# A change to a kernel

A Trainium2 kernel in Tile. Each change is traced through the code before it is run; then its result is given, and at the end why.

## The inputs

From the reference program:

~~~python
D_MODEL = 1024
BATCH = 1
SEQ = 256
DEPTH = 2
POOL_WINDOWS = (2, 4, 8, 16)
N_POOL_GROUPS = len(POOL_WINDOWS)
POOL_WIDTH = D_MODEL // 2
POOL_GROUP = POOL_WIDTH // N_POOL_GROUPS
RET_HEADS = 4
RET_QK_DIM = 64
RET_V_DIM = 128
RET_WIDTH = RET_HEADS * RET_V_DIM
RET_CHUNK = 128
ROPE_BASE = 10000.0
AB_SPLITS = (POOL_WIDTH,
             POOL_WIDTH + RET_HEADS * RET_QK_DIM,
             POOL_WIDTH + 2 * RET_HEADS * RET_QK_DIM,
             POOL_WIDTH + 2 * RET_HEADS * RET_QK_DIM + RET_WIDTH)
AB_IN = POOL_WIDTH + 2 * RET_HEADS * RET_QK_DIM + 2 * RET_WIDTH
AB_OUT_IN = POOL_WIDTH + RET_WIDTH
HGRN_HEADS = 8
HGRN_EXPAND = 128
HGRN_FDIM = HGRN_HEADS * HGRN_EXPAND
HGRN_V_DIM = D_MODEL // HGRN_HEADS
HGRN_CHUNK = 32
C_SPLITS = (HGRN_FDIM, 2 * HGRN_FDIM, 2 * HGRN_FDIM + D_MODEL)
C_IN = 2 * HGRN_FDIM + 2 * D_MODEL
PEER_HEADS = 8
PEER_NKEYS = 128
PEER_EXPERTS = PEER_NKEYS * PEER_NKEYS
PEER_KEY_DIM = 256
PEER_HALF = PEER_KEY_DIM // 2
def setup_inputs(seed=0):
    out = dict(first_inputs(seed))
    for name, value in second_inputs(seed + 1).items():
        if name != "x":
            out[name + "_2"] = value
    return out
def setup_inputs(seed=0):
    import zlib
    import numpy as np
    out = dict(_drawn_inputs(seed))
    spreads = {}
    factors = {'pool_scale': 3.306, 'ret_norm_g': 3.698, 'hgrn_norm_g': 4.118}
    for name, (base, spread) in spreads.items():
        noise = np.random.default_rng([zlib.crc32(name.encode()), seed]).standard_normal(out[name].shape)
        drawn = base * np.exp(spread * noise) if base else spread * noise
        out[name] = jnp.asarray(drawn.astype(out[name].dtype))
    for name, factor in factors.items():
        out[name] = (out[name] * factor).astype(out[name].dtype)
    return out
~~~

## The kernel

This version passes the check below. Parts that the changes do not touch are left out, as marked.

~~~python
import math
from contextlib import ExitStack
import numpy as np
import concourse.bass as bass
import concourse.tile as tile
from concourse import mybir
from concourse.masks import make_identity
from concourse._compat import with_exitstack
F32 = mybir.dt.float32
F32R = mybir.dt.float32r
F16 = mybir.dt.float16
U32 = mybir.dt.uint32
AF = mybir.ActivationFunctionType
ALU = mybir.AluOpType
AX = mybir.AxisListType.X
P = 128
T = 256
NT = 2
D = 1024
KT = D // P
META = 16
L = META + T
NCHUNK = 64
HEADS = 8
TOPK = 16
ALPHA = 4 ** 0.25
LN_EPS = 1e-5
EPS = 1e-6
LOWEST = -3.0e38
TG = 8
GSCALE = 1024.0
URGENT = 400
POOL_EVERY = 3
TAIL = 3
BG_TOP = 1250
BG_GATE = 1250
class Kern:
    def __init__(self, ctx, tc, a):
        self.tc, self.nc, self.a = tc, tc.nc, a
        pool = lambda name, bufs, **kw: ctx.enter_context(tc.tile_pool(name=name, bufs=bufs, **kw))
        self.const = pool("const", 1)
        self.slots = pool("slots", 4)
        self.ring = pool("ring", 2)
        self.xt = pool("xt", 1)
        self.res = pool("res", 1)
        self.ohp = pool("ohp", 2)
        self.small = pool("small", 2)
        self.dram = pool("dram", 2, space=bass.MemoryType.DRAM)
        self.pacc = pool("pacc", 2, space=bass.MemoryType.PSUM)
        self.pmm = pool("pmm", 4, space=bass.MemoryType.PSUM)
        self.queue = []
        nc = self.nc
        self.ident = self.const.tile([P, P], F32, name="ident")
        make_identity(nc, self.ident)
        self.eps_ln = self.const.tile([P, 1], F32, name="eps_ln")
        nc.vector.memset(self.eps_ln, LN_EPS)
        self.eps_rms = self.const.tile([P, 1], F32, name="eps_rms")
        nc.vector.memset(self.eps_rms, EPS)
    def tables(self):
        nc = self.nc
        self.iota_exp = self.const.tile([P, P, TG], F16, name="iota_exp")
        self.iota16 = self.const.tile([P, TOPK], F32, name="iota16")
        nc.gpsimd.dma_start(out=self.iota16, in_=self.a["c_iota"][0:TOPK].partition_broadcast(P))
        ior = self.small.tile([P, P], F32, name="ior", bufs=1)
        nc.gpsimd.dma_start(out=ior, in_=self.a["c_iota"].partition_broadcast(P))
        nc.gpsimd.tensor_copy(self.iota_exp, ior.unsqueeze(2).to_broadcast([P, P, TG]))
    def mm(self):
        return self.pmm.tile([P, 512], F32, tag="mm", name="mm")
    def acc(self):
        return self.pacc.tile([P, 1024], F32, tag="acc", name="acc")
    def slot(self):
        return Carve(self.slots.tile([P, 8192], F32, tag="slot", name="slot"))
    def xsplit_tiles(self):
        xh = self.xt.tile([P, KT, L], F32R, tag="xh", name="xh")
        xl = self.xt.tile([P, KT, L], F32R, tag="xl", name="xl")
        return xh, xl
    def tick(self):
        for g in list(self.queue):
            if next(g, self) is self:
                self.queue.remove(g)
    def drain(self):
        while self.queue:
            self.tick()
    def paced(self, work, budget):
        credit = 0.0
        while True:
            credit += budget
            with self.tc.issue_after(self.last.ins):
                while credit > 0:
                    c = next(work, self)
                    if c is self:
                        return
                    if not c:
                        credit = 0.0
                        break
                    credit -= c
            yield
    def split(self, hi, lo, src, scale=None):
        nc = self.nc
        if scale is None:
            nc.scalar.copy(hi, src)
            return nc.vector.tensor_sub(lo, src, hi)
        else:
            nc.scalar.activation(hi, src, AF.Copy, scale=scale)
            return nc.vector.scalar_tensor_tensor(lo, src, scale, hi.bitcast(F32), op0=ALU.mult, op1=ALU.subtract)
    def feed(self, plan):
        self.pool_every = 0
        def pieces():
            n = 0
            for dram in plan:
                for c in range(dram.shape[0]):
                    r = self.ring.tile([P, 1024], F32, tag="raw", name="raw", bufs=4)
                    hi = self.ring.tile([P, 1024], F32R, tag="hi", name="hi", bufs=3)
                    lo = self.ring.tile([P, 1024], F32R, tag="lo", name="lo", bufs=3)
                    self.nc.sync.dma_start(out=r, in_=dram[c])
                    n += 1
                    if self.pool_every and n % self.pool_every == 0:
                        self.nc.scalar.copy(hi, r)
                        self.nc.gpsimd.tensor_sub(lo, r, hi)
                    else:
                        self.last = self.split(hi, lo, r)
                    yield hi, lo
        self.pieces = pieces()
        self.ahead = []
        self.look(2)
    def look(self, n, after=None):
        with ExitStack() as st:
            if after is not None:
                st.enter_context(self.tc.issue_after(after.ins))
            while len(self.ahead) < n:
                self.ahead.append(next(self.pieces, None))
    def wsplit(self, k=None):
        self.ahead.append(next(self.pieces, None))
        t = self.ahead.pop(0)
        return t if k is None else tuple(x.rearrange("p (k n) -> p k n", k=k) for x in t)
    def to_dmajor(self, xh, xl, src, off, rows, scale_cols=None):
        nc = self.nc
        n = src.shape[-1] // P
        per = min(512 // rows, n)
        last = None
        for k0 in range(0, n, per):
            ps = self.mm()
            m = min(per, n - k0)
            for i in range(m):
                k = k0 + i
                nc.tensor.transpose(ps[:, i * rows:(i + 1) * rows], src[:, k * P:(k + 1) * P],
                                    self.ident[:rows, :rows])
            if scale_cols is None:
                v = ps[:, :m * rows].rearrange("p (k t) -> p k t", k=m)
                last = self.split(xh[:, k0:k0 + m, off:off + rows], xl[:, k0:k0 + m, off:off + rows], v)
            else:
                for i in range(m):
                    k = k0 + i
                    last = self.split(xh[:, k, off:off + rows], xl[:, k, off:off + rows],
                                      ps[:, i * rows:(i + 1) * rows], scale=scale_cols[:, k:k + 1])
        return last
    def mm3(self, out, lhs, rhs, first, last):
        (ah, al), (bh, bl) = lhs, rhs
        nc = self.nc
        nc.tensor.matmul(out, ah, bh, start=first, stop=False)
        nc.tensor.matmul(out, ah, bl, start=False, stop=False)
        nc.tensor.matmul(out, al, bh, start=False, stop=last)
    def bcast_row(self, out, dram_row):
        self.nc.gpsimd.dma_start(out=out, in_=dram_row.partition_broadcast(P))
    def rstd(self, out, var, eps, scale=1.0):
        nc = self.nc
        nc.scalar.activation(out, var, AF.Sqrt, bias=eps[:out.shape[0]], scale=scale)
        nc.vector.reciprocal(out, out)
    def preload_sqrt(self):
        t = self.small.tile([P, 1], F32, name="warm")
        self.tc.keep_in_program_order(self.nc.scalar.activation(t, self.eps_ln, AF.Sqrt))
    def moments(self, src, rows=P):
        nc = self.nc
        st = self.small.tile([P, 2, 6], F32, name="st")
        for i in range(2):
            nc.vector.bn_stats(out=st[:rows, i], in_=src[:, i * 512:(i + 1) * 512])
        mv = self.small.tile([P, 2], F32, name="mv")
        nc.vector.bn_aggr(out=mv[:rows], in_=st[:rows].rearrange("p a b -> p (a b)"))
        return mv
    def layer_norm(self, h, pre, gb, x=None, then=None):
        nc = self.nc
        last = None
        with self.tc.high_priority(URGENT):
            for tb in range(NT):
                src = h[:, tb]
                st = self.small.tile([P, 2, 6], F32, name="st")
                for i in range(2):
                    e = slice(i * 512, (i + 1) * 512)
                    nc.vector.scalar_tensor_tensor(src[:, e], src[:, e], ALPHA, pre[tb][:, e],
                                                   op0=ALU.mult, op1=ALU.add)
                    nc.vector.bn_stats(out=st[:, i], in_=src[:, e])
                mv = self.small.tile([P, 2], F32, name="mv")
                nc.vector.bn_aggr(out=mv, in_=st.rearrange("p a b -> p (a b)"))
                rs = self.small.tile([P, 1], F32, name="rs")
                self.rstd(rs, mv[:, 1:2], self.eps_ln)
                for i in range(2):
                    e = slice(i * 512, (i + 1) * 512)
                    nc.vector.scalar_tensor_tensor(h[:, tb, e], src[:, e], mv[:, 0:1], gb[:, 0, e],
                                                   op0=ALU.subtract, op1=ALU.mult)
                    nc.vector.scalar_tensor_tensor(h[:, tb, e], h[:, tb, e], rs, gb[:, 1, e],
                                                   op0=ALU.mult, op1=ALU.add)
                    if x:
                        last = self.to_dmajor(x[0][:, 4 * i:], x[1][:, 4 * i:], h[:, tb, e], META + tb * P, P)
                if then:
                    last = then(tb)
        if last:
            self.look(2, last)
    def rms_norm(self, h, row, n, x, tb):
        nc = self.nc
        ss = self.small.tile([P, 2], F32, name="ss2")
        for i in range(2):
            e = slice(i * 512, (i + 1) * 512)
            nc.scalar.activation(n[:, tb, e], h[:, tb, e], AF.Square, accum_out=ss[:, i:i + 1])
        rs = self.small.tile([P, 1], F32, name="rs")
        nc.vector.tensor_add(rs, ss[:, 0:1], ss[:, 1:2])
        self.rstd(rs, rs, self.eps_rms, scale=1.0 / D)
        for i in range(2):
            e = slice(i * 512, (i + 1) * 512)
            nc.vector.scalar_tensor_tensor(n[:, tb, e], h[:, tb, e], rs, row[:, e], op0=ALU.mult, op1=ALU.mult)
            if x:
                last = self.to_dmajor(x[0][:, 4 * i:], x[1][:, 4 * i:], n[:, tb, e], META + tb * P, P)
        return last if x else None
    def rms_scale(self, src, rows=P):
        nc = self.nc
        mv = self.moments(src, rows)
        rs = self.small.tile([P, 1], F32, name="rs")
        nc.vector.scalar_tensor_tensor(rs[:rows], mv[:rows, 0:1], mv[:rows, 0:1], mv[:rows, 1:2],
                                       op0=ALU.mult, op1=ALU.add)
        self.rstd(rs[:rows], rs[:rows], self.eps_rms)
        return rs
    def load_rows(self, w, *rows):
        t = w.take([len(rows), D])
        for i, r in enumerate(rows):
            self.bcast_row(t[:, i], r)
        return t
    def spill(self, h):
        d = self.dram.tile([P, NT, D], F32, tag="h", name="hd")
        self.nc.gpsimd.dma_start(out=d, in_=h)
        return d
    def reload(self, w, d):
        h = w.take([NT, D])
        self.nc.gpsimd.dma_start(out=h, in_=d)
        return h
    def opening(self, groups):
        n = [len(g[1]) for g in groups]
        at = [0] * len(groups)
        for part in range(3):
            for i, (out, terms) in enumerate(groups):
                for a, b, p in terms:
                    if p == part:
                        self.nc.tensor.matmul(out, a, b, start=at[i] == 0, stop=at[i] == n[i] - 1)
                        at[i] += 1
    def first_tok(self, xh, xl):
# ... lines 254 to 256 left out
        for tb in range(NT):
            t = slice(META + tb * P, META + (tb + 1) * P)
            terms = []
            for k in range(KT):
                hi, lo = (w[:, k % 4] for w in ws[k // 4])
                terms += [(xh[:, k, t], hi, 0), (xl[:, k, t], hi, 1), (xh[:, k, t], lo, 2)]
            groups.append((ps[tb], terms))
        self.opening(groups)
        self.tick()
        self.tick()
        return ps
    def first_dm(self, xh, xl, off):
        groups = []
        for _ in range(2):
            hi, lo = self.wsplit(KT)
            terms = []
            for k in range(KT):
                terms += [(hi[:, k], xh[:, k, off:], 0), (hi[:, k], xl[:, k, off:], 1), (lo[:, k], xh[:, k, off:], 2)]
            groups.append((self.mm()[:, :L - off], terms))
        self.opening(groups)
        self.tick()
        self.tick()
        return [g[0] for g in groups]
    def proj_tok(self, xh, xl):
        ps = [self.mm()[:, :256] for _ in range(NT)]
        for kk in range(0, KT, 4):
            hi, lo = self.wsplit(4)
            for tb in range(NT):
                t = slice(META + tb * P, META + (tb + 1) * P)
                for i in range(4):
                    k = kk + i
                    self.mm3(ps[tb], (xh[:, k, t], xl[:, k, t]), (hi[:, i], lo[:, i]), k == 0, k == KT - 1)
            self.tick()
        return ps
    def proj_dm(self, xh, xl, off):
        hi, lo = self.wsplit(KT)
        ps = self.mm()[:, :L - off]
        for k in range(KT):
            self.mm3(ps, (hi[:, k], lo[:, k]), (xh[:, k, off:], xl[:, k, off:]), k == 0, k == KT - 1)
        self.tick()
        return ps
    def out_rows(self, n, y, accs, after=lambda k: None):
        def row(yk, w, tb, m, k):
            t, e = slice(tb * P, (tb + 1) * P), slice(m * 512, (m + 1) * 512)
            self.mm3(accs[tb][:, e], (yk[0][:, t], yk[1][:, t]), (w[0][:, e], w[1][:, e]), k == 0, k == n - 1)
        nxt = y(0)
        for k in range(n - TAIL):
            cur, nxt = nxt, y(k + 1)
            w = self.wsplit()
            for tb in range(NT):
                for m in range(2):
                    row(cur, w, tb, m, k)
            self.tick()
            after(k)
        ys = [nxt] + [y(k) for k in range(n - TAIL + 1, n)]
        self.look(TAIL)
        ws = [self.ahead.pop(0) for _ in range(TAIL)]
        for tb in range(NT):
            for m in range(2):
                for i in range(TAIL):
                    row(ys[i], ws[i], tb, m, n - TAIL + i)
    def peer(self, xh, xl, keys, late):
        nc = self.nc
        sc = self.slot()
        ks = self.slot()
        keysT = ks.take([HEADS, 2, P])
        nc.sync.dma_start(out=keysT, in_=keys)
        qsb = [ks.take([2, T]) for _ in range(2)]
        dec = ks.take([NT, 3, P])
        ku = ks.take([NT, 2, P]).bitcast(U32)
        it = ks.take([NT, HEADS * TOPK]).bitcast(F16).rearrange("p b (h i k) -> p b h i k", h=HEADS, i=2)
        eq = ks.take([NT, P * TOPK // 2]).bitcast(F16).rearrange("p b (s k) -> p b s k", k=TOPK)
        S = sc.take([HEADS, NT, 2, P])
        V = sc.take([NT, HEADS, 2, TOPK])
        I = sc.take([NT, HEADS, 2, TOPK]).bitcast(U32)
        best = sc.take([NT, HEADS, TOPK])
        pos = sc.take([NT, HEADS, TOPK]).bitcast(U32)
        work = sc.take([NT, 2, P])
        cand = sc.take([NT, TOPK, TOPK])
        trs = self.res.tile([P, 4, T], F16, tag="trs", name="trs")
        def top16(vals, idx, src, wk):
            n = 340 if src.shape[-1] > P else 210
            nc.vector.max(out=vals[:, 0:8], in_=src)
            yield n
            nc.vector.max_index(out=idx[:, 0:8], in_max=vals[:, 0:8], in_values=src)
            yield n
            nc.vector.match_replace(out=wk, in_to_replace=vals[:, 0:8], in_values=src, imm_value=LOWEST)
            yield n
            nc.vector.max(out=vals[:, 8:16], in_=wk)
            yield n
            nc.vector.max_index(out=idx[:, 8:16], in_max=vals[:, 8:16], in_values=wk)
            yield n
        def abreast(gens):
            while gens:
                for g in list(gens):
                    c = next(g, self)
                    if c is self:
                        gens.remove(g)
                    else:
                        yield c
        def retrieve(h):
            yield from abreast([top16(V[:, tb, h, p], I[:, tb, h, p], S[:, h, tb, p], work[:, tb, p])
                                for tb in range(NT) for p in range(2)])
            for tb in range(NT):
                nc.vector.tensor_add(cand[:, tb], V[:, tb, h, 0].unsqueeze(2).to_broadcast([P, TOPK, TOPK]),
                                     V[:, tb, h, 1].unsqueeze(1).to_broadcast([P, TOPK, TOPK]))
                yield 340
            yield from abreast([top16(best[:, tb, h], pos[:, tb, h], cand[:, tb].rearrange("p a b -> p (a b)"),
                                      work[:, tb].rearrange("p a b -> p (a b)")) for tb in range(NT)])
        def finish(tb):
            f, kt, eqt, itt = dec[:, tb], ku[:, tb], eq[:, tb], it[:, tb]
            g = f[:, 2].rearrange("p (h k) -> p h k", h=HEADS)
            sm = self.small.tile([P, HEADS, 1], F32, tag="sm", name="sm")
            nc.vector.tensor_sub(g, best[:, tb], best[:, tb, :, 0:1].to_broadcast([P, HEADS, TOPK]))
            nc.scalar.activation(g, g, AF.Exp)
            pf = pos[:, tb].rearrange("p h k -> p (h k)")
# ... lines 373 to 378 left out
            for p in range(2):
                e4 = eqt.rearrange("p (h s) k -> p h s k", h=HEADS)
                for i in range(2):
                    s = slice(i * 64, (i + 1) * 64)
                    nc.vector.tensor_tensor(eqt[:, s], f[:, p, s].unsqueeze(2).to_broadcast([P, 64, TOPK]),
                                            self.iota16.unsqueeze(1).to_broadcast([P, 64, TOPK]), op=ALU.is_equal)
                    yield 1150
                    hs = slice(i * 4, (i + 1) * 4)
                    nc.vector.tensor_tensor(e4[:, hs], e4[:, hs],
                                            itt[:, hs, p].unsqueeze(2).to_broadcast([P, 4, TOPK, TOPK]), op=ALU.mult)
                    yield 600
                    nc.vector.tensor_reduce(out=f[:, p, s].unsqueeze(2), in_=eqt[:, s], axis=AX, op=ALU.add)
                    yield 1150
            nc.vector.tensor_reduce(out=sm, in_=g, axis=AX, op=ALU.add)
            nc.vector.reciprocal(sm, sm)
            nc.vector.tensor_scalar_mul(sm, sm, GSCALE)
            nc.vector.tensor_mul(g, g, sm.to_broadcast([P, HEADS, TOPK]))
            yield 800
            yield 0
# ... lines 398 to 400 left out
            c = slice(tb * P, (tb + 1) * P)
            nc.scalar.copy(trs[:, 0:2, c], ps[:, :256].rearrange("p (i t) -> p i t", i=2))
            gt = ps[:, 256:384]
            nc.vector.tensor_copy(trs[:, 2, c], gt)
            nc.vector.tensor_sub(trs[:, 3, c], gt, trs[:, 2, c])
            yield 500
        ready = []
        def retrieval():
            for h in range(HEADS):
                while len(ready) <= h:
                    yield 0
                yield from retrieve(h)
            yield from abreast([finish(0), finish(1)])
        def similar(h, q):
            qs = qsb[h % 2]
            for i in range(2):
                nc.scalar.copy(qs[:, i], q[i])
            yield
            s = self.mm().rearrange("p (t i n) -> p t i n", t=NT, i=2)
            for tb in range(NT):
                for p in range(2):
                    nc.tensor.matmul(s[:, tb, p], qs[:, p, tb * P:(tb + 1) * P], keysT[:, h, p], start=True, stop=True)
            nc.scalar.copy(S[:, h], s)
            ready.append(h)
        def product():
            ps = self.mm().rearrange("p (i t) -> p i t", i=2)
            for i in range(2):
                hi, lo = self.wsplit(KT)
                for k in range(KT):
                    self.mm3(ps[:, i], (hi[:, k], lo[:, k]), (xh[:, k, META:], xl[:, k, META:]), k == 0, k == KT - 1)
                self.tick()
            return ps
        self.queue.append(self.paced(retrieval(), BG_TOP))
        for h in range(HEADS):
            if h == 0:
                q = self.first_dm(xh, xl, META)
            else:
                q = product()
                q = [q[:, 0], q[:, 1]]
            self.queue.append(similar(h, q))
        act = [None] * 4
        half = NCHUNK // 2
        def scores(c):
            q, j = divmod(2 * c, 32)
            if j == 0:
                act[q] = self.slot().take([32, T])
            ps = product()
            nc.scalar.activation(act[q][:, j:j + 2], ps, AF.Gelu)
        def onehots(hf, tg):
            ts = slice(tg * TG, (tg + 1) * TG)
            oh2 = self.ohp.tile([P, P, TG], F16, tag="oh2", name="oh2")
            oh1 = self.ohp.tile([P, 64, TG], F16, tag="oh1", name="oh1", bufs=1)
            nc.vector.tensor_tensor(oh1, self.iota_exp[:, hf * 64:(hf + 1) * 64],
                                    trs[:, 0, ts].unsqueeze(1).to_broadcast([P, 64, TG]), op=ALU.is_equal)
            nc.vector.tensor_tensor(oh2, self.iota_exp, trs[:, 1, ts].unsqueeze(1).to_broadcast([P, P, TG]),
                                    op=ALU.is_equal)
            gs = []
            for i in range(2):
                g = self.ohp.tile([P, 64, TG], F16, tag=f"g{i}", name="g")
                nc.vector.tensor_tensor(g, oh1, trs[:, 2 + i, ts].unsqueeze(1).to_broadcast([P, 64, TG]), op=ALU.mult)
                gs.append(g)
            return ts, oh2, gs
        def apply(hf, ts, oh2, gs):
            G = self.mm().rearrange("p (t j) -> p t j", t=TG)
            for t in range(TG):
                for i in range(2):
                    nc.tensor.matmul(G[:, t], oh2[:, :, t], gs[i][:, :, t], start=i == 0, stop=i == 1)
            for q in range(2):
                v = act[2 * hf + q][:, :, ts].rearrange("p j t -> p t j")
                nc.vector.scalar_tensor_tensor(v, G[:, :, q * 32:(q + 1) * 32], 1.0 / GSCALE, v,
                                               op0=ALU.mult, op1=ALU.mult)
        def gates(hf):
            last = None
            for tg in range(T // TG + 1):
                cur = onehots(hf, tg) if tg < T // TG else None
                yield 1700
                if last:
                    apply(hf, *last)
                    yield 700
                last = cur
        def coef(e):
            q, j = divmod(e, 32)
            ch = self.ring.tile([P, T], F32R, tag="ch", name="ch", bufs=3)
            cl = self.ring.tile([P, T], F32R, tag="cl", name="cl", bufs=3)
            self.split(ch, cl, act[q][:, j])
            return ch, cl
        for c in range(half):
            scores(c)
        self.drain()
        self.queue.append(self.paced(gates(0), BG_GATE))
        for c in range(half, NCHUNK):
            scores(c)
        self.drain()
        self.queue.append(self.paced(gates(1), BG_GATE))
        accs = [self.acc() for _ in range(NT)]
        def after(e):
            if e == NCHUNK - 3:
                self.drain()
            if e == 40:
                self.queue.append(late(accs))
            if e == 2 * NCHUNK - 8:
                self.preload_sqrt()
        self.out_rows(2 * NCHUNK, coef, accs, after)
        return accs
    def mixer_ab(self, xh, xl):
        nc, a = self.nc, self.a
        A, B, Y = self.slot(), self.slot(), self.slot()
# ... lines 508 to 524 left out
        def rotate(dst, ps, tb):
            hv = lambda t: t.rearrange("p (h e i) -> p h e i", h=4, e=2)
            t = tmp[:, tb]
            for e in range(2):
                nc.vector.tensor_mul(hv(t)[:, :, e], hv(ps)[:, :, 1 - e],
                                     rot[:, 1, tb, e * 32:(e + 1) * 32].unsqueeze(1).to_broadcast([P, 4, 32]))
            d = dst.rearrange("p (h i) -> p h i", h=4)
            nc.vector.tensor_mul(d, ps.rearrange("p (h i) -> p h i", h=4),
                                 rot[:, 0, tb].unsqueeze(1).to_broadcast([P, 4, 64]))
            nc.vector.tensor_add(dst, dst, t)
        def retention():
# ... lines 536 to 559 left out
            for tb in range(NT):
                o = oa[:, tb * 512:(tb + 1) * 512]
                for h in range(4):
                    e = slice(h * P, (h + 1) * P)
                    if tb == 0:
                        nc.tensor.matmul(o[:, e], sc[:, h, :P], v[:, 0, e], start=True, stop=True)
                    else:
                        nc.tensor.matmul(o[:, e], sc[:, h, P:T], v[:, 0, e], start=True, stop=False)
                        nc.tensor.matmul(o[:, e], sc[:, h, T:], v[:, 1, e], start=False, stop=True)
                yield
                st = self.small.tile([P, 4, 6], F32, name="hst")
                mv = self.small.tile([P, 4, 2], F32, name="hmv")
                rs = self.small.tile([P, 4, 1], F32, name="hrs")
# ... lines 573 to 577 left out
                for h in range(4):
                    e = slice(h * P, (h + 1) * P)
                    nc.vector.tensor_scalar(yb[:, tb, e], o[:, e], mv[:, h, 0:1], rs[:, h],
                                            op0=ALU.subtract, op1=ALU.mult)
        def pooling():
            while len(done) < 6:
# ... lines 584 to 615 left out
        for tb in range(NT):
            nc.vector.tensor_mul(yb[:, tb], yb[:, tb], sg[:, tb])
        def after(k):
            if k == 0:
                for tb in range(NT):
                    self.to_dmajor(yt[:, 0, 4:], yt[:, 1, 4:], yb[:, tb], tb * P, P, scale_cols=col[:, 4:])
                self.preload_sqrt()
        self.out_rows(KT, lambda k: (yt[:, 0, k], yt[:, 1, k]), accs, after)
        return accs
    def lower_bounds(self, lo_b):
        nc = self.nc
        c = self.small.tile([P, 4, KT], F32, name="lbc", bufs=1)
# ... lines 628 to 644 left out
        d = self.dram.tile([2, D], F32, tag="lb", name="lb")
# ... lines 646 to 648 left out
    def mixer_c(self, xh, xl, lo_b, w):
        nc, a = self.nc, self.a
        A, C, S = self.slot(), self.slot(), self.slot()
# ... lines 652 to 672 left out
        stt = self.small.tile([P, NT, HEADS, 6], F32, name="cst", bufs=1)
        mv = self.small.tile([P, NT, HEADS, 2], F32, name="cmv", bufs=1)
        ss = self.small.tile([P, NT, HEADS, 1], F32, name="css", bufs=1)
# ... lines 676 to 747 left out
        def state_lane(odd):
            for hd in range(odd, HEADS, 2):
                while got["i"] <= hd // 2 or got.get("k", 0) <= 2 * (hd // 4) + 1:
                    yield
                yield from states(hd)
                yield
                got["s", odd] = hd + 1
        def attend_lane(odd):
            for hd in range(odd, HEADS, 2):
                while got["q"] <= hd or got.get(("s", hd % 2), 0) <= hd or got.get("k", 0) <= hd // 2:
                    yield
                yield from attend(hd)
        self.queue += [decays(), state_lane(0), state_lane(1), attend_lane(0), attend_lane(1)]
        for c in range(4):
            ps = self.proj_tok(xh, xl) if c else self.first_tok(xh, xl)
            n = slice(c * 256, (c + 1) * 256)
            for tb in range(NT):
# ... lines 765 to 767 left out
                nc.vector.tensor_add(ft, ft, lo_b[:, 0, n])
                nc.vector.tensor_scalar(ktok[:, tb, n], ft, -1.0, 1.0, op0=ALU.mult, op1=ALU.add)
            got["f"] += 1
        for c in range(4):
# ... lines 772 to 791 left out
        def y(hd):
            e = slice(hd * P, (hd + 1) * P)
            ps = self.mm()[:, :T]
            for tb in range(NT):
                nc.vector.scalar_tensor_tensor(sg[:, tb, e], os[tb][:, e], ss[:, tb, hd], sg[:, tb, e],
                                               op0=ALU.mult, op1=ALU.mult)
                nc.tensor.transpose(ps[:, tb * P:(tb + 1) * P], sg[:, tb, e], self.ident)
            self.split(yh[:, hd, META:], yl[:, hd, META:], ps, scale=col[:, hd:hd + 1])
# ... lines 800 to 804 left out
    def mixer_ssd(self, xh, xl):
        nc, a = self.nc, self.a
        H, G, W = 24, 4, 384
        A, B, C, E = self.slot(), self.slot(), self.slot(), self.slot()
# ... lines 809 to 820 left out
        cw = C.take([20, 5])
        sw = C.take([4, 3])
        col = C.take([12])
        cvr = [E.take([L]) for _ in range(2)]
        xst = [E.take([L]) for _ in range(2)]
        am = E.take([2, 6, P])
        Mt = E.take([2, 6, P])
        cbm = E.take([2, P])
        yo = E.take([2, W])
        row = E.take([3, H])
        dtm = E.take([3, H])
        av = E.take([3, H])
        ea = E.take([NT, H])
        ds = E.take([2, H])
        tot = E.take([H])
        sp = E.take([4, 3 * H])
        ones = E.take([P])
        wdt = E.take([KT, H])
        wdt2 = [self.ring.tile([P, T], F32R, tag=t, name=t, bufs=3)[:, :KT * H].rearrange("p (k n) -> p k n", k=KT)
                for t in ("ch", "cl")]
        scx = E.take([4, L])
        dtd = E.take([L])
        for t, n in ((tri, "c_tri"), (cw, "conv_w"), (sw, "conv_sc"), (col, "ssd_col"), (wdt, "w_dt")):
            nc.scalar.dma_start(out=t, in_=a[n])
        for i, n in enumerate(("dt_bias_2", "a_log_2", "d_skip_2")):
            self.bcast_row(row[:, i], a[n][0])
        nc.gpsimd.memset(ones, 1.0)
        nc.gpsimd.memset(sp, 0.0)
        le, gt = tri[:, 0], tri[:, 1]
        sl = [slice(0, META), slice(META, META + P), slice(META + P, L)]
        rows = [META, P, P]
        got = {"x": 0, "dt": 0, "z": 0, "u0": 0, "u1": 0, "s": 0}
        def steps():
            self.split(*wdt2, wdt)
            yield
            yield
            ps = self.mm()[:H, :L]
            for k in range(KT):
                self.mm3(ps, (wdt2[0][:, k], wdt2[1][:, k]), (xh[:, k], xl[:, k]), k == 0, k == KT - 1)
            nc.scalar.copy(dtd[:H], ps)
            yield
# ... lines 862 to 864 left out
            for b in range(3):
                nc.vector.tensor_add(sp[:rows[b], 0, b * H:(b + 1) * H], ps[:rows[b], b * H:(b + 1) * H], row[:rows[b], 0])
            yield
            x_, e_, z_, w_ = (sp[:, i] for i in range(4))
            nc.vector.tensor_single_scalar(e_, x_, -1.0, op=ALU.mult)
            nc.vector.tensor_tensor(e_, e_, x_, op=ALU.min)
            nc.scalar.activation(e_, e_, AF.Exp)
            nc.scalar.activation(row[:, 1], row[:, 1], AF.Exp)
            yield
            nc.vector.tensor_single_scalar(z_, e_, 2.0, op=ALU.add)
            nc.vector.reciprocal(z_, z_)
            nc.vector.tensor_mul(z_, z_, e_)
            nc.vector.tensor_mul(w_, z_, z_)
            nc.vector.tensor_scalar(e_, w_, 1.0 / 17, 1.0 / 15, op0=ALU.mult, op1=ALU.add)
            yield
            for d in (13, 11, 9, 7, 5, 3, 1):
# ... lines 881 to 886 left out
            dtf = dtm.rearrange("p b h -> p (b h)")
            nc.vector.scalar_tensor_tensor(dtf, e_, 2.0, x_, op0=ALU.mult, op1=ALU.add)
            nc.vector.scalar_tensor_tensor(av, dtm, -1.0, row[:, 1].unsqueeze(1).to_broadcast([P, 3, H]),
                                           op0=ALU.mult, op1=ALU.mult)
            yield
            ps = self.mm()
# ... lines 893 to 902 left out
        def heads(t):
            return t.rearrange("p (h i) -> p h i", i=64)
        def per_head(t, n):
            return t.unsqueeze(2).to_broadcast([t.shape[0], n, 64])
        def turn(m, x):
            yield
# ... lines 909 to 913 left out
            if m < 4:
                e = slice(m * P, (m + 1) * P)
                nc.scalar.copy(Bt[:, 1:, e], ptv)
                nc.scalar.copy(Bt[:META, 0, e], pt[:META, T:T + P])
            else:
                e = slice((m - 8) * P, (m - 7) * P)
                nc.scalar.copy(xs[:, :, e], ptv)
                nc.scalar.copy(xsm[:META, e], pt[:META, T:T + P])
                got["x"] += 1
        def prepare(g):
# ... lines 924 to 927 left out
            for tb in range(NT):
                nc.gpsimd.tensor_mul(heads(y[:, tb, e]), heads(xs[:, tb, e]), per_head(row[:, 2, hs], 6))
            yield
            for tb in range(NT):
# ... lines 932 to 971 left out
        def prepare_lane():
            for g in range(G):
                while got["x"] < 3 * (g + 1) or not got["dt"]:
                    yield
                yield from prepare(g)
        def lane(tb):
            for g in range(G):
                while got["s"] <= g:
                    yield
                yield from unit(g, tb)
                got[f"u{tb}"] = g + 1
        rs = self.small.tile([P, NT, G, 1], F32, name="grs", bufs=1)
        mv = self.small.tile([P, NT, G, 2], F32, name="gmv", bufs=1)
        st = self.small.tile([P, NT, G, 6], F32, name="gst", bufs=1)
# ... lines 986 to 1040 left out
        for tb in range(NT):
# ... lines 1042 to 1044 left out
        def after(k):
            if k == 0:
                for tb in range(NT):
                    self.to_dmajor(yt[:, 0], yt[:, 1], y[:, tb, D:], tb * P, P, scale_cols=col[:, 8:])
                for j in range(4):
                    self.split(yt[:, 0, 4 + j], yt[:, 1, 4 + j], scx[:, j, META:])
                self.preload_sqrt()
        self.out_rows(2 * KT, lambda k: (yh[:, k, META:], yl[:, k, META:]) if k < KT else (yt[:, 0, k - KT], yt[:, 1, k - KT]),
                      accs, after)
        return accs
class Carve:
    def __init__(self, t):
        self.t, self.at = t, 0
    def take(self, shape):
        n = math.prod(shape)
        assert self.at + n <= 8192, (self.at, n)
        v = self.t[:, self.at:self.at + n]
        self.at += n
        if len(shape) == 1:
            return v
        names = "abcd"[:len(shape)]
        pat = f"p ({' '.join(names)}) -> p {' '.join(names)}"
        return v.rearrange(pat, **dict(zip(names, shape)))
def cols_k(w):
    n = w.shape[1] // P
    return np.ascontiguousarray(w.reshape(KT, P, n, P).transpose(2, 1, 0, 3)).reshape(n, P, D)
def halves_k(w):
    n = w.shape[1] // 256
    return np.ascontiguousarray(w.reshape(2, 4, P, n, 256).transpose(3, 0, 2, 1, 4)).reshape(2 * n, P, D)
def rows_k(w):
    return np.ascontiguousarray(w).reshape(-1, P, D)
def keys_t(k):
    return np.ascontiguousarray(k.transpose(3, 0, 1, 2))
def shape_constants():
# ... lines 1079 to 1081 left out
    inv = f32(1.0) / (f32(10000.0) ** np.linspace(0.0, 1.0, 32, dtype=f32))
    ang = t.astype(f32)[:, None] * inv[None, :].astype(f32)
    cos, sin = np.cos(ang).astype(f32), np.sin(ang).astype(f32)
    rot = np.stack([np.concatenate([cos, cos], 1), np.concatenate([-sin, sin], 1)])
    lg = np.log1p(-np.exp2(-5.0 - np.arange(4.0)))
    diff = t[None, :] - i[:, None]
    dec = np.where(diff[:, None] >= 0, 0.125 * np.exp(lg[None, :, None] * np.maximum(diff[:, None], 0)), 0.0)
    band = []
    for w in (2, 4, 8, 16):
        s, u = t[:, None], t[None, :]
        m = np.where((u >= s) & (u - s < w), 1.0 / np.minimum(u + 1, w), 0.0) - (u == s)
        band.append(np.concatenate([m[:P], m[P:, P:]], axis=1))
    same = i[:, None] // 32 == i[None, :] // 32
    le, gt = i[:, None] <= i[None, :], i[:, None] > i[None, :]
    return {
        "c_iota": i.astype(f32),
# ... lines 1098 to 1101 left out
        "c_bgt": (same & gt).astype(f32),
        "c_cm": (i[:, None] // 32 == np.arange(4)[None, :]).astype(f32),
        "c_tri": np.stack([le, gt], axis=1).astype(f32),
    }
def columns(x):
    return np.ascontiguousarray(x.reshape(-1, P).T)
def layouts(i):
# ... lines 1109 to 1116 left out
    order = cat([np.arange(1536, 2560), np.arange(1536)])
    cw = cat([cw, cb[None]])[:, order]
    out = dict(shape_constants())
    out.update(
# ... lines 1121 to 1123 left out
        ab_col=columns(cat([i["pool_scale"][0], i["ret_norm_g"][0]])),
        ab_out=rows_k(i["ab_w_out"][0]),
        c_fi=halves_k(c[:, 1024:3072]),
        c_q=cols_k(c[:, :1024]),
        c_g=halves_k(c[:, 3072:]),
        hgrn_lb=i["hgrn_lb"],
        c_col=columns(i["hgrn_norm_g"][0]),
        c_out=rows_k(i["c_w_out"][0]),
        ln_g=i["ln_g"], ln_b=i["ln_b"],
        meta=i["meta_tokens_2"],
        g_mix_2=i["g_mix_2"], g_ffn_2=i["g_ffn_2"],
        ssd_in=cols_k(cat([xbc[:, order], scc, scx, scb], axis=1)),
        ssd_z=halves_k(z),
        w_dt=np.ascontiguousarray(dt.reshape(KT, P, 24).transpose(1, 0, 2)),
        conv_w=np.ascontiguousarray(cw.reshape(5, 20, P).transpose(2, 1, 0)),
        conv_sc=np.ascontiguousarray(i["conv_sc_w_2"][0].reshape(3, 4, P).transpose(2, 1, 0)),
        dt_bias_2=i["dt_bias_2"], a_log_2=i["a_log_2"], d_skip_2=i["d_skip_2"],
        ssd_col=columns(i["ssd_norm_w_2"][0]),
        ssd_out=rows_k(i["w_out_2"][0]),
        g_final_2=i["g_final_2"],
    )
    tabs = [(i["peer_w_q"][l], i["peer_sub_keys"][l], i["peer_u"][l], i["peer_v"][l]) for l in range(2)]
    tabs.append((i["w_q_2"][0], i["sub_keys_2"][0], i["expert_u_2"][0], i["expert_v_2"][0]))
    for l, (wq, keys, u, v) in enumerate(tabs):
        out[f"wq{l}"], out[f"keys{l}"] = cols_k(wq), keys_t(keys)
        out[f"ut{l}"], out[f"vt{l}"] = cols_k(u.T), rows_k(v)
    return out
PLAN = ("ab_in ab_out wq0 ut0 vt0 c_fi c_q c_g c_out wq1 ut1 vt1 ssd_in ssd_z ssd_out wq2 ut2 vt2").split()
@with_exitstack
def build(ctx, tc, a, out):
    nc = tc.nc
    K = Kern(ctx, tc, a)
    w = K.slot()
    h = w.take([NT, D])
    for tb in range(NT):
        for i in range(2):
            e = slice(i * 512, (i + 1) * 512)
            nc.sync.dma_start(out=h[:, tb, e], in_=a["x"][tb * P:(tb + 1) * P, e])
    x = K.xsplit_tiles()
    for tb in range(NT):
        K.to_dmajor(*x, h[:, tb], META + tb * P, P)
    K.feed([a[n] for n in PLAN])
    K.tables()
    gb = K.load_rows(w, a["ln_g"][0, 0], a["ln_b"][0, 0])
    pre = K.mixer_ab(*x)
    x = K.xsplit_tiles()
    K.layer_norm(h, pre, gb, x)
    hd = K.spill(h)
    kept = {}
    def before_c(accs):
        w = kept["w"] = K.slot()
        kept["gb"] = K.load_rows(w, a["ln_g"][0, 1], a["ln_b"][0, 1])
        kept["lb"] = w.take([2, D])
        kept["h"] = K.reload(w, hd)
        yield from K.lower_bounds(kept["lb"])
    pre = K.peer(*x, a["keys0"], before_c)
    w, h = kept["w"], kept["h"]
    x = K.xsplit_tiles()
    K.layer_norm(h, pre, kept["gb"], x)
    pre = K.mixer_c(*x, kept["lb"], w)
# ... lines 1184 to 1189 left out
    def before_ssd(accs):
        w = kept["w"] = K.slot()
        kept["gb"] = K.load_rows(w, a["ln_g"][1, 1], a["ln_b"][1, 1])
        row = kept["row"] = K.load_rows(w, a["g_mix_2"][0])
        mt = kept["n"] = w.take([NT, D])
        mt = mt[:, 0]
# ... lines 1196 to 1200 left out
        rs = K.rms_scale(mt[:META], META)
        nc.vector.scalar_tensor_tensor(mt[:META], mt[:META], rs[:META], row[:META, 0], op0=ALU.mult, op1=ALU.mult)
        yield
        ps = K.mm()
# ... lines 1205 to 1207 left out
    pre = K.peer(*x, a["keys1"], before_ssd)
    h = kept["h"]
    x = K.xsplit_tiles()
    K.split(x[0][:, :, :META], x[1][:, :, :META], kept["mT"])
    n = kept["n"]
    K.layer_norm(h, pre, kept["gb"], then=lambda tb: K.rms_norm(h, kept["row"][:, 0], n, x, tb))
    hd = K.spill(h)
    pre = K.mixer_ssd(*x)
    w = K.slot()
    row = K.load_rows(w, a["g_ffn_2"][0])
    h = K.reload(w, hd)
    n = w.take([NT, D])
    x = K.xsplit_tiles()
    with tc.high_priority(URGENT):
        for tb in range(NT):
            for i in range(2):
                e = slice(i * 512, (i + 1) * 512)
                nc.vector.tensor_add(h[:, tb, e], h[:, tb, e], pre[tb][:, e])
            last = K.rms_norm(h, row[:, 0], n, x, tb)
    K.look(2, last)
    hd = K.spill(h)
    def before_end(accs):
        w = kept["w"] = K.slot()
        kept["row"] = K.load_rows(w, a["g_final_2"])
        kept["h"] = K.reload(w, hd)
        yield
    pre = K.peer(*x, a["keys2"], before_end)
    h, row = kept["h"], kept["row"]
    n = kept["w"].take([NT, D])
    for tb in range(NT):
        for i in range(2):
            e = slice(i * 512, (i + 1) * 512)
            nc.vector.tensor_add(h[:, tb, e], h[:, tb, e], pre[tb][:, e])
        K.rms_norm(h, row[:, 0], n, None, tb)
        for i in range(2):
            e = slice(i * 512, (i + 1) * 512)
            nc.sync.dma_start(out=out[tb * P:(tb + 1) * P, e], in_=n[:, tb, e])
def kernel(**inputs):
    import concourse.bacc as bacc
    from concourse.bass_utils import run_bass_kernel_spmd
    nc = bacc.Bacc("TRN2", target_bir_lowering=False, num_devices=1)
    arrays = layouts(inputs)
    a = {k: nc.dram_tensor(k, v.shape, mybir.dt.from_np(v.dtype), kind="ExternalInput").ap()
         for k, v in arrays.items()}
    out = nc.dram_tensor("out", (T, D), F32, kind="ExternalOutput").ap()
    with tile.TileContext(nc) as tc:
        build(tc, a, out)
    r = run_bass_kernel_spmd(nc, [arrays], core_ids=[0])
    return np.asarray(r.results[0]["out"]).reshape(1, T, D)
~~~

## The check

Each version is built for the chip and then run in the instruction-level simulator with its race detector on. The run must end, and the outputs must be finite and agree with the reference within bounds. A version can fail by a data race, a semaphore race, a deadlock, NaN or inf, wrong values, a read of memory that it has not written, or a refusal by the build. The simulator fills memory that was never written with NaN and refuses most reads of bytes that still belong to an earlier tile. Tile gives a tile its slot at its first write; tiles of one tag take their slots in the order in which the code first writes them, while other ready work may be reordered; a deadlock over slots is found when the kernel is built. The race detector takes semaphore waits and drains, with what follows from them, as order. Queue order serves between TensorE's matmuls and transposes, except in the row-tile case below; on another engine it does not order a compute instruction's write after an earlier compute instruction's read, whatever the distance. It also counts as data races, when nothing orders them, two engines on one PSUM bank and 32-partition quadrant, reads included; two matmuls from different row tiles of one tiling mode into one bank and quadrant; and two Pool instructions in which different Q7 cores both read or both write the same 16 partitions, the cores being counted from each operand's start partition. A wait on an engine's compute instruction covers its earlier compute instructions. Most reads of SBUF or PSUM bytes last written under another tensor's name are refused, padding included.

## Change 1, to the kernel above

~~~diff
--- before.py
+++ after.py
@@ -31,7 +31,7 @@
 GSCALE = 1024.0
 URGENT = 400
 POOL_EVERY = 3
-TAIL = 3
+TAIL = 4
 BG_TOP = 1250
 BG_GATE = 1250
 class Kern:
@@ -107,11 +107,17 @@
         self.pool_every = 0
         def pieces():
             n = 0
-            for dram in plan:
+            for dram, ends in plan:
                 for c in range(dram.shape[0]):
                     r = self.ring.tile([P, 1024], F32, tag="raw", name="raw", bufs=4)
-                    hi = self.ring.tile([P, 1024], F32R, tag="hi", name="hi", bufs=3)
-                    lo = self.ring.tile([P, 1024], F32R, tag="lo", name="lo", bufs=3)
+                    i = c - (dram.shape[0] - TAIL)
+                    if ends and i >= 0:
+                        if i == 0:
+                            tail = self.slot().take([TAIL, 2, 1024]).bitcast(F32R)
+                        hi, lo = tail[:, i, 0], tail[:, i, 1]
+                    else:
+                        hi = self.ring.tile([P, 1024], F32R, tag="hi", name="hi", bufs=3)
+                        lo = self.ring.tile([P, 1024], F32R, tag="lo", name="lo", bufs=3)
                     self.nc.sync.dma_start(out=r, in_=dram[c])
                     n += 1
                     if self.pool_every and n % self.pool_every == 0:
@@ -130,7 +136,7 @@
             while len(self.ahead) < n:
                 self.ahead.append(next(self.pieces, None))
     def wsplit(self, k=None):
-        self.ahead.append(next(self.pieces, None))
+        self.look(3)
         t = self.ahead.pop(0)
         return t if k is None else tuple(x.rearrange("p (k n) -> p k n", k=k) for x in t)
     def to_dmajor(self, xh, xl, src, off, rows, scale_cols=None):
@@ -203,8 +209,6 @@
                         last = self.to_dmajor(x[0][:, 4 * i:], x[1][:, 4 * i:], h[:, tb, e], META + tb * P, P)
                 if then:
                     last = then(tb)
-        if last:
-            self.look(2, last)
     def rms_norm(self, h, row, n, x, tb):
         nc = self.nc
         ss = self.small.tile([P, 2], F32, name="ss2")
@@ -309,7 +313,7 @@
             self.tick()
             after(k)
         ys = [nxt] + [y(k) for k in range(n - TAIL + 1, n)]
-        self.look(TAIL)
+        self.look(TAIL + 3)
         ws = [self.ahead.pop(0) for _ in range(TAIL)]
         for tb in range(NT):
             for m in range(2):
@@ -317,8 +321,8 @@
                     row(ys[i], ws[i], tb, m, n - TAIL + i)
     def peer(self, xh, xl, keys, late):
         nc = self.nc
+        ks = self.slot()
         sc = self.slot()
-        ks = self.slot()
         keysT = ks.take([HEADS, 2, P])
         nc.sync.dma_start(out=keysT, in_=keys)
         qsb = [ks.take([2, T]) for _ in range(2)]
@@ -480,8 +484,8 @@
                 last = cur
         def coef(e):
             q, j = divmod(e, 32)
-            ch = self.ring.tile([P, T], F32R, tag="ch", name="ch", bufs=3)
-            cl = self.ring.tile([P, T], F32R, tag="cl", name="cl", bufs=3)
+            ch = self.ring.tile([P, T], F32R, tag="ch", name="ch", bufs=4)
+            cl = self.ring.tile([P, T], F32R, tag="cl", name="cl", bufs=4)
             self.split(ch, cl, act[q][:, j])
             return ch, cl
         for c in range(half):
@@ -836,7 +840,7 @@
         sp = E.take([4, 3 * H])
         ones = E.take([P])
         wdt = E.take([KT, H])
-        wdt2 = [self.ring.tile([P, T], F32R, tag=t, name=t, bufs=3)[:, :KT * H].rearrange("p (k n) -> p k n", k=KT)
+        wdt2 = [self.ring.tile([P, T], F32R, tag=t, name=t, bufs=4)[:, :KT * H].rearrange("p (k n) -> p k n", k=KT)
                 for t in ("ch", "cl")]
         scx = E.take([4, L])
         dtd = E.take([L])
@@ -1149,6 +1153,7 @@
         out[f"ut{l}"], out[f"vt{l}"] = cols_k(u.T), rows_k(v)
     return out
 PLAN = ("ab_in ab_out wq0 ut0 vt0 c_fi c_q c_g c_out wq1 ut1 vt1 ssd_in ssd_z ssd_out wq2 ut2 vt2").split()
+ENDS = ("ab_out", "vt0", "c_out", "vt1", "ssd_out", "vt2")
 @with_exitstack
 def build(ctx, tc, a, out):
     nc = tc.nc
@@ -1162,7 +1167,7 @@
     x = K.xsplit_tiles()
     for tb in range(NT):
         K.to_dmajor(*x, h[:, tb], META + tb * P, P)
-    K.feed([a[n] for n in PLAN])
+    K.feed([(a[n], n in ENDS) for n in PLAN])
     K.tables()
     gb = K.load_rows(w, a["ln_g"][0, 0], a["ln_b"][0, 0])
     pre = K.mixer_ab(*x)
@@ -1223,8 +1228,7 @@
             for i in range(2):
                 e = slice(i * 512, (i + 1) * 512)
                 nc.vector.tensor_add(h[:, tb, e], h[:, tb, e], pre[tb][:, e])
-            last = K.rms_norm(h, row[:, 0], n, x, tb)
-    K.look(2, last)
+            K.rms_norm(h, row[:, 0], n, x, tb)
     hd = K.spill(h)
     def before_end(accs):
         w = kept["w"] = K.slot()
~~~

### Trace

1. Hunks in order.
 - `TAIL` goes from 3 to 4.
 - `feed`: the last `TAIL` chunks of a marked plan entry get `hi`/`lo` views in a tile of tag `slot`; other chunks keep ring tags `hi`/`lo`, bufs 3.
 - `wsplit`: an unconditional append becomes `self.look(3)`.
 - `layer_norm`: the trailing `self.look(2, last)` goes.
 - `out_rows`: `look(TAIL)` becomes `look(TAIL + 3)`.
 - `peer`: the calls for `ks` and `sc` swap.
 - `coef`: `ch`/`cl` go to bufs 4.
 - `wdt2` uses the same tags at bufs 4.
 - `ENDS` is new, and the plan becomes pairs.
 - `build`: `K.look(2, last)` goes.

2. `TAIL` and `out_rows`, with n = 128. The loop runs k = 0..123. In it `cur, nxt = nxt, y(k + 1)` reaches y(124), then `ys` adds y(125), y(126), y(127). Four `ch` and four `cl` tiles are alive together, and bufs 4 holds them. With n = 8 the loop runs k = 0..3, so `k == 0` and, in `peer`, `e == 61`, `40` and `120` are all still reached. Nothing is skipped in the printed callbacks.

3. Queue counts. After `look(2)`, the first `wsplit` fills `ahead` to 3 and pops to 2, as the append did. At the end of the `out_rows` loop two pieces are ahead, tail i = 0 and 1. `look(7)` adds tail 2 and 3 and three pieces of the next plan entry; four are popped and three stay. The next first `wsplit` pulls none and the second pulls one, leaving 2. For `first_dm` that makes four pieces pulled before `opening`, the same number as before. The fourth ring write waits only for matmuls that do not need it. After `vt2`, `next(self.pieces, None)` gives three `None` entries that nobody pops.

4. Does the three-piece prefetch overrun the ring? Its three `hi` and `lo` buffers were last used by chunks n-7..n-5, whose matmuls sit in the loop before the tail. Those releases do not need the prefetched pieces, so the prefetch can proceed. Removing the two `look(2, ...)` calls drops only a queue-order edge; data waits on the ring tiles come from their own accesses.

5. The tail view: `take([TAIL, 2, 1024])` is 4·2·1024 = 8192 elements, exactly the limit of the assert. `tail[:, i, 0]` is [128, 1024], F32R. Its bytes are written by `split` (ScalarE, VectorE) or by the ScalarE copy plus `gpsimd.tensor_sub`, all in SBUF. The matmuls read the same view, under the same tile. `tail` is bound at i = 0 and lives in the generator through i = 3. Operand types match the ring's.

6. Can the tail tile find one of four slots?
 - `vt` entries: chunk 124 is pulled at k = 122. `act[0]` (e < 32) has been read for the last time, so `late`'s `w` can take its slot; `act[1]` and `act[2]` are dead by e = 96. A slot is available.
 - `ssd_out`: chunk 12 comes at k = 10. `E`'s last printed read is `scx` in `after(0)`. `E` is available.
 - `ab_out`: chunk 4 comes at k = 2. `w` holds `h` and `gb`; of A, B and Y only the slot with `yt` must survive `after(0)`, as far as the printed lines show. The assignment of views is left out.
 - `c_out`: chunk 4 comes at k = 2; y(4)..y(7) read `sg`, `ss` and `col`. If all three slots are busy, the tail copy waits for y(7). y(7) needs no tail piece, and only `yh` and `yl` go on to the matmuls, so three slots cannot all be held by them. The allocation lines are left out, but no cycle shows.

7. Swapping `ks` and `sc`: a slot is given at first write. `keysT` is written by the DMA before `S` is written in `similar`, so the swap changes little. `paced` binds to `self.last`; `drain` at e = 61 ends the paced work long before a tail split could become `self.last` in that phase. The next peer's `self.last` is a later piece of the ring. That question is answered by the `drain` call.

8. Space. `ch` and `cl` each gain one [128, 256] F32R buffer: 1024 B each, 2048 B per partition. All pools are entered on one `ctx`, so they coexist. Bytes per partition:
 - slots: 4 · 32768 = 131072.
 - ring: raw 16384, hi 12288, lo 12288, ch 4096, cl 4096 = 49152; running 180224.
 - xt: 2 · 8 · 272 · 4 = 17408; running 197632.
 - res: `trs` 4 · 256 · 2 = 2048; running 199680.
 - ohp: `oh2` 2 · 2048, `oh1` 1024, `g0` and `g1` 2 · 1024 each = 9216; running 208896.
 - const: `ident` 512, `iota_exp` 2048, `iota16` 64, two eps columns padded to 32 each = 2688; running 211584.
 - small: `ior` 512; running 212096.

9. The rest of `small`, padded to 32 B. Bufs 2: `warm` 64, `st` 128, `mv` 64, `ss2` 64, `rs` 64, `sm` 64, `hst` 192, `hmv` 64, `hrs` 64 = 768. Bufs 1: `lbc` 128, `cst` 384, `cmv` 128, `css` 64, `grs` 32, `gmv` 64, `gst` 192 = 992. Sum 1760, giving 213856 B.

10. The Trainium skill's SBUF page puts the trn2 partition at 224 KiB, less 16 KiB of descriptor scratch, about 208 KiB usable: 229376 − 16384 = 212992 B. The total of 213856 is 864 B over. Before the change it was 211808, which fits with 1184 B to spare, consistent with a passing version.

11. Does another reading of the small tags rescue it? Merging by variable name, one buffer for the merged groups: `st` 192, `mv` 128, `ss` 64, `rs` 32, `sm` 64, `t` 64, `c` 128, `stt` 384 = 1056. Then 212096 + 1056 = 213152, still 160 B over. Tiles in left-out lines could only add. The remaining uncertainty is the word "about" in the usable size.

12. Weighing. The slot traffic and the ring counts show no certain fault; the riskiest access there is the `c_out` tail, whose wait does not feed back on itself in the printed lines. The space total comes first, since it would stop the build on every schedule. The forecast is a refusal for lack of SBUF space, caused by the two added `ch`/`cl` buffers, with a margin small enough to leave some doubt.

Verdict before the run: the build refuses it (chance of passing: 23 in 100).

### Result

The version was refused by the build.

~~~text
ValueError: Not enough space for pool "small" with 2.21875 kb per partition, max_allocated=0 in MemoryType.SB. There was 1.21875 kb per partition left
  Pool allocated at kernel.py:40
  line 1258, in kernel: build(tc, a, out)
~~~

## Why change 1 failed

Another version passed the same check. Against the failing version:

~~~diff
--- before.py
+++ after.py
@@ -453,16 +453,15 @@
         def onehots(hf, tg):
             ts = slice(tg * TG, (tg + 1) * TG)
             oh2 = self.ohp.tile([P, P, TG], F16, tag="oh2", name="oh2")
-            oh1 = self.ohp.tile([P, 64, TG], F16, tag="oh1", name="oh1", bufs=1)
+            gs = [self.ohp.tile([P, 64, TG], F16, tag=f"g{i}", name="g") for i in range(2)]
+            oh1 = gs[0]
             nc.vector.tensor_tensor(oh1, self.iota_exp[:, hf * 64:(hf + 1) * 64],
                                     trs[:, 0, ts].unsqueeze(1).to_broadcast([P, 64, TG]), op=ALU.is_equal)
             nc.vector.tensor_tensor(oh2, self.iota_exp, trs[:, 1, ts].unsqueeze(1).to_broadcast([P, P, TG]),
                                     op=ALU.is_equal)
-            gs = []
-            for i in range(2):
-                g = self.ohp.tile([P, 64, TG], F16, tag=f"g{i}", name="g")
-                nc.vector.tensor_tensor(g, oh1, trs[:, 2 + i, ts].unsqueeze(1).to_broadcast([P, 64, TG]), op=ALU.mult)
-                gs.append(g)
+            for i in (1, 0):
+                nc.vector.tensor_tensor(gs[i], oh1, trs[:, 2 + i, ts].unsqueeze(1).to_broadcast([P, 64, TG]),
+                                        op=ALU.mult)
             return ts, oh2, gs
         def apply(hf, ts, oh2, gs):
             G = self.mm().rearrange("p (t j) -> p t j", t=TG)
~~~

The cause is space. `coef` and `wdt2` raise `ch` and `cl` from `bufs=3` to `bufs=4`. Each extra buffer is `[P, T]` F32R, 256 · 4 = 1024 B per partition, so the `ring` pool grows by 2048 B.

The message says that pool "small" needs 2.21875 kb, which is 2272 B, and that 1.21875 kb, or 1248 B, was left. The shortfall is 1024 B. Without the extra 2048 B, 3296 B would have been left: the earlier kernel fitted with 1024 B to spare, and that margin protected it. `small` itself did not grow; by the message it is the pool that no longer fits.

The rule comes from the message: each pool must fit in what the others leave. A pool holds `bufs` slots per tag, so the code gives the growth.

The repair drops the tag `oh1`, 64 · 8 · 2 = 1024 B at `bufs=1`, exactly the shortfall. It sets `oh1 = gs[0]` and multiplies in the order `for i in (1, 0)`, so `gs[1]` is formed before `gs[0]` is overwritten in place. That cures the fault, with nothing to spare by the message's numbers.

The build refuses this version, so no program exists and nothing reaches a chip.

The trace in hindsight. The forecast was right. Steps 8 to 10 decided it, from the 2048 B of added `ch`/`cl`. Step 9's sum for `small` is exact: 512 + 1760 = 2272 B, the size in the message.

Step 10 is false in "864 B over" and "1184 B to spare": both are 1024 B. The 160 B between lie either in the sum of the other pools or in the usable size, which the Trainium skill gives as about 208 KiB; the message does not say which.

Step 11's merged reading, "still 160 B over", is excluded: it would make `small` 512 + 1056 = 1568 B, not 2272.

Step 6 rested on left-out allocation lines for `ab_out` and `c_out`. The passing version keeps the tail slots, `look(3)` and the swap, so those doubts are settled there.

To carry over. When a change raises `bufs` on a tag in a kernel whose SBUF is nearly full, add every pool in bytes, one-buffer temporaries included, and compare the growth with the spare space; the pool named in the refusal need not be the one that grew.
